# A change to a kernel

A Trainium2 kernel in raw Bass. Each change is traced through the code before it is run; then its result is given, and at the end why.

## The inputs

From the reference program:

~~~python
D_MODEL = 1024
BATCH = 1
SEQ = 512
DEPTH = 2
CHUNK = 64
Q_BLOCK = 128
N_MIXERS = 3
D_FF = 2816
EPS = 1e-6
A_HEADS = 8
A_KV_HEADS = 2
A_GROUP = A_HEADS // A_KV_HEADS
A_HEAD_DIM = 128
IDX_HEADS = 8
IDX_DIM = 64
TOPK_MAX = 256
A_SIZES = (A_HEADS * A_HEAD_DIM, A_KV_HEADS * A_HEAD_DIM, A_KV_HEADS * A_HEAD_DIM, IDX_HEADS * IDX_DIM, IDX_DIM, IDX_HEADS)
B_HEADS = 8
B_HEAD_DIM = 128
B_SIZES = (B_HEADS * B_HEAD_DIM, B_HEADS * B_HEAD_DIM, B_HEADS * B_HEAD_DIM, B_HEADS, B_HEADS * B_HEAD_DIM)
C_HEADS = 4
C_KEY_DIM = D_MODEL // 2
C_VAL_DIM = D_MODEL
C_HK = C_KEY_DIM // C_HEADS
C_HV = C_VAL_DIM // C_HEADS
C_GATE_RANK = 16
C_GATE_TAU = 16.0
C_SIZES = (C_KEY_DIM, C_KEY_DIM, C_VAL_DIM, C_VAL_DIM, C_GATE_RANK)
N_A = len(range(0, DEPTH, N_MIXERS))
N_B = len(range(1, DEPTH, N_MIXERS))
N_C = len(range(2, DEPTH, N_MIXERS))
kernel_name = "hybrid_dsa_fox_gla_macaron_adaln"
_drawn_inputs = setup_inputs
def setup_inputs(seed: int = 0) -> dict:
    key = jax.random.key(seed)
    ks = jax.random.split(key, 24)
    nrm = lambda k, shape, s: jax.random.normal(k, shape, jnp.float32) * s
    D = D_MODEL
    return {
        "x": nrm(ks[0], (BATCH, SEQ, D), 1.0),
        "c": nrm(ks[1], (BATCH, D), 1.0),
        "mod_w": nrm(ks[2], (DEPTH, D, 9 * D), 0.5 * D ** -0.5),
        "mod_b": nrm(ks[3], (DEPTH, 9 * D), 0.02),
        "ffn1_w_gu": nrm(ks[4], (DEPTH, D, 2 * D_FF), D ** -0.5),
        "ffn1_w_down": nrm(ks[5], (DEPTH, D_FF, D), D_FF ** -0.5),
        "ffn2_w_gu": nrm(ks[6], (DEPTH, D, 2 * D_FF), D ** -0.5),
        "ffn2_w_down": nrm(ks[7], (DEPTH, D_FF, D), D_FF ** -0.5),
        "post_gain": 1.0 + nrm(ks[8], (DEPTH, D), 0.02),
        "dsa_w_in": nrm(ks[9], (N_A, D, sum(A_SIZES)), D ** -0.5),
        "dsa_q_gain": 1.0 + nrm(ks[10], (N_A, A_HEAD_DIM), 0.02),
        "dsa_k_gain": 1.0 + nrm(ks[11], (N_A, A_HEAD_DIM), 0.02),
        "dsa_w_out": nrm(ks[12], (N_A, A_HEADS * A_HEAD_DIM, D), (A_HEADS * A_HEAD_DIM) ** -0.5),
        "fox_w_in": nrm(ks[13], (N_B, D, sum(B_SIZES)), D ** -0.5),
        "fox_f_bias": jax.random.uniform(ks[14], (N_B, B_HEADS), jnp.float32, 1.0, 4.0),
        "fox_q_gain": 1.0 + nrm(ks[15], (N_B, B_HEAD_DIM), 0.02),
        "fox_k_gain": 1.0 + nrm(ks[16], (N_B, B_HEAD_DIM), 0.02),
        "fox_w_out": nrm(ks[17], (N_B, B_HEADS * B_HEAD_DIM, D), (B_HEADS * B_HEAD_DIM) ** -0.5),
        "gla_w_in": nrm(ks[18], (N_C, D, sum(C_SIZES)), D ** -0.5),
        "gla_w_gate_up": nrm(ks[19], (N_C, C_GATE_RANK, C_KEY_DIM), C_GATE_RANK ** -0.5),
        "gla_b_gate": nrm(ks[20], (N_C, C_KEY_DIM), 0.1),
        "gla_o_gain": 1.0 + nrm(ks[21], (N_C, C_HV), 0.02),
        "gla_w_out": nrm(ks[22], (N_C, C_VAL_DIM, D), C_VAL_DIM ** -0.5),
    }
def setup_inputs(seed=0):
    import zlib
    import numpy as np
    out = dict(_drawn_inputs(seed))
    spreads = {}
    factors = {'dsa_q_gain': 8.0, 'dsa_k_gain': 8.0, 'fox_q_gain': 21.596, 'fox_k_gain': 8.0}
    for name, (base, spread) in spreads.items():
        noise = np.random.default_rng([zlib.crc32(name.encode()), seed]).standard_normal(out[name].shape)
        drawn = base * np.exp(spread * noise) if base else spread * noise
        out[name] = __import__('jax').numpy.asarray(drawn.astype(out[name].dtype))
    for name, factor in factors.items():
        out[name] = (out[name] * factor).astype(out[name].dtype)
    return out
~~~

## The kernel

This version passes the check below. Parts that the changes do not touch are left out, as marked.

~~~python
from contextlib import ExitStack
import concourse.bass as bass
from concourse import mybir
from concourse.alu_op_type import AluOpType as ALU
F32 = mybir.dt.float32
F32R = mybir.dt.float32r
BF16 = mybir.dt.bfloat16
ACT = mybir.ActivationFunctionType
P = 128
D = 1024
SEQ = 512
KT = D // P
NB = SEQ // P
# ... lines 14 to 16 left out
EPS = 1e-6
HEADS = 8
# ... lines 19 to 28 left out
TAKEN = -3e38
RING = 4
MODC = 512
MOD_COLS = 9 * D // P
# ... lines 33 to 38 stand in the diff
FFN_UNITS = 2 * FF_TILES + 3 * KT
DSA_UNITS = 5 + 2 * KV_HEADS + HEADS + KT
FOX_UNITS = 1 + 4 * HEADS + KT
FFN_BASE = [0, FFN_UNITS + DSA_UNITS, 2 * FFN_UNITS + DSA_UNITS, 3 * FFN_UNITS + DSA_UNITS + FOX_UNITS]
# ... lines 43 to 58 left out
def build(nc, x, c, mod_w, mod_b, ffn1_w_gu, ffn1_w_down, ffn2_w_gu, ffn2_w_down, post_gain,
# ... lines 60 to 62 left out
    with ctx:
        def sb(name, shape, dt=F32):
            return ctx.enter_context(nc.sbuf_tensor(name, shape, dt))
        def sem(name):
            return ctx.enter_context(nc.semaphore(name))
# ... lines 68 to 70 left out
        xT = sb("xT", [P, KT, SEQ])
        h_hi = sb("h_hi", [P, KT, SEQ], F32R)
        h_lo = sb("h_lo", [P, KT, SEQ], F32R)
        hid_hi = sb("hid_hi", [P, KT, SEQ], F32R)
        hid_lo = sb("hid_lo", [P, KT, SEQ], F32R)
        mod_raw = sb("mod_raw", [P, 2, 2, MODC])
        mod_acc = sb("mod_acc", [P, MODC])
        act_tmp = sb("act_tmp", [P, 2, SEQ])
        dve_tmp = sb("dve_tmp", [P, 2, SEQ])
# ... lines 80 to 85 stand in the diff
        ones = sb("ones", [P, P])
        minus_half = sb("minus_half", [P, NB * HEADS])
        modb = sb("modb", [P, 2 * MOD_COLS])
        modc = sb("modc", [P, 2 * MOD_COLS])
        cols = sb("cols", [P, 28])
        cond = sb("cond", [P, KT])
        scale1 = sb("scale1", [P, KT])
# ... lines 93 to 95 left out
        var = sb("var", [P, 2, NB * HEADS])
        rstd = sb("rstd", [P, 2, NB * HEADS])
# ... lines 98 to 104 left out
        qk = sb("qk", [P, 4, SEQ], F32R)
# ... lines 106 to 111 left out
        def piece(at, n):
            return arena[:, at:at + n]
        x_in = piece(0, NB * D).rearrange("p (b n) -> p b n", b=NB)
        rows = piece(4096, 128)
        modb_rows = piece(4224, 256).rearrange("p (l n) -> p l n", l=2)
        y_out = piece(0, NB * D).rearrange("p (b n) -> p b n", b=NB)
        mod_row = [ssum[0:1, :], sq[0:1, 0, :]]
        first_acc = [mod_acc, piece(4480, MODC)]
# ... lines 120 to 122 left out
        x_slot = [tiles_of(piece(2 * MODC * s, 2 * MODC)) for s in range(NB)]
        raw_slot = [mod_raw[:, s, :, :] for s in range(2)]
        spare_slot = tiles_of(piece(4992, 2 * MODC))
        mod_slots = (raw_slot + [wraw_slot[2], wraw_slot[3]]
                     + [wraw_slot[0], wraw_slot[1], act_tmp[:, :, :], spare_slot]
                     + [dve_tmp[:, :, :]] + x_slot
                     + [raw_slot[1], act_tmp[:, :, :], spare_slot])
        mask = piece(0, KEYS)
        iq = piece(1280, 4 * SEQ).rearrange("p (t n) -> p t n", t=4)
        relu = piece(3328, 2 * SEQ).rearrange("p (t n) -> p t n", t=2)
        ikx = piece(4352, SEQ)
        ikd = piece(4864, SEQ)
# ... lines 135 to 140 stand in the diff
        fox_nb = piece(2560, 2 * SEQ).rearrange("p (t n) -> p t n", t=2)
        fox_S = [piece(3584, KEYS), piece(4864, KEYS)]
        cum = piece(4864, SEQ)
        cum_hi, cum_lo = hid_hi[0:HEADS, KT - 1, :], hid_lo[0:HEADS, KT - 1, :]
        bank = [ctx.enter_context(nc.psum_tensor(f"bank{i}", [P, SEQ], F32)) for i in range(8)]
        S_BANK, T_BANK, KV_BANK, STAT, RB, MODB, OB, VB = (4, 5), (6, 2), (2, 3), 3, 6, 5, 7, 4
        K_BANK = (2, 6)
        raw_in = [sem(f"raw_in{s}") for s in range(RING)]
        hi_ready, lo_ready, unit_done, evicted = sem("hi_ready"), sem("lo_ready"), sem("unit_done"), sem("evicted")
        x_load, small_load, const_ready, bf_ready = sem("x_load"), sem("small_load"), sem("const_ready"), sem("bf_ready")
        rows_turned, cols_ready, cond_ready = sem("rows_turned"), sem("cols_ready"), sem("cond_ready")
# ... lines 152 to 159 stand in the diff
        normed, h_rounded, h_ready = sem("normed"), sem("h_rounded"), sem("h_ready")
        act_out, hid_rounded, hid_ready = sem("act_out"), sem("hid_rounded"), sem("hid_ready")
        posted = sem("posted")
        linked = sem("linked")
        ik_spread, iw_turned, dots_done, relu_ready, relu_used = (
            sem("ik_spread"), sem("iw_turned"), sem("dots_done"), sem("relu_ready"), sem("relu_used"))
        qk_sq, qk_stat, k_rb, k_ready = sem("qk_sq"), sem("qk_stat"), sem("k_rb"), sem("k_ready")
        v_turned, v_rounded, v_ready = sem("v_turned"), sem("v_rounded"), sem("v_ready")
        q_rounded, qk_normed, qk_rounded = sem("q_rounded"), sem("qk_normed"), sem("qk_rounded")
        s_done, masked, negmax_ready, exp_done, p_ready = (
            sem("s_done"), sem("masked"), sem("negmax_ready"), sem("exp_done"), sem("p_ready"))
        p_turned, pt_rounded, pt_ready = sem("p_turned"), sem("pt_rounded"), sem("pt_ready")
# ... lines 172 to 177 stand in the diff
        def dn(f):
            return (ffn1_w_down, ffn2_w_down)[f % 2][f // 2]
        def blocks(w, r0, k, c0, n):
            return w[r0:r0 + k * P, bass.ds(c0, n)].rearrange("(k p) n -> p k n", p=P)
# ... lines 182 to 192 left out
        def _(sp):
# ... lines 194 to 220 left out
            for f in range(16):
# ... lines 222 to 225 left out
                if f == 14:
                    sp.wait_ge(mod_direct, 1)
# ... lines 228 to 244 left out
        def _(pool):
            pool.memset(ident[:, :], 0.0).then_inc(const_ready, 1)
            pool.memset(causal[:, :], 0.0).then_inc(const_ready, 1)
            pool.memset(ones[:, :], 1.0).then_inc(const_ready, 1)
# ... lines 249 to 254 left out
            def fill(c0, i, q):
                layer, col = c0 // MOD_CHUNKS, (c0 % MOD_CHUNKS) * MODC + i * MODC
                if 4 * c0 + q >= 18:
                    pool.wait_ge(mod_step, 2 * (4 * (c0 - PE_CHUNKS) + q - 1) + i * 8)
                pool.dma_start(mod_raw[:, q % 2, :, :], blocks(mod_w[layer], 2 * q * P, 2, col, MODC))\
# ... lines 260 to 263 left out
                        fill(c0, i, q)
            def job(j, n, at=0):
                pool.wait_ge(var_ready, j + 1)
                pool.tensor_tensor(rstd[:, j % 2, at:at + n], var[:, j % 2, at:at + n], minus_half[:, 0:n], ALU.pow)\
                    .then_inc(rstd_ready, 1)
            job(0, 4)
            pool.wait_ge(mod_step, 16)
            pool.wait_ge(mod_direct, 2)
            for q in range(4):
                fill(4, 0, q)
            chunks(5, 16)
            job(1, 4)
            pool.wait_ge(evicted, DSA_BASE + 5)
            pool.dma_start(ikd[64:128, :], ikx[0:64, :]).then_inc(ik_spread, 16)
            pool.dma_start(act_tmp[0:8, 0, :], ikx[64:72, :]).then_inc(ik_spread, 16)
            job(2, 8)
            def lo(n):
                pool.wait_ge(hi_ready, n + 1)
                pool.tensor_tensor(wlo[:, n % RING, :, :], wraw[:, n % RING, :, :],
                                   whi[:, n % RING, :, :].bitcast(F32), ALU.subtract).then_inc(lo_ready, 1)
            pool.wait_ge(lo_ready, DSA_BASE + 12)
            for j in range(HEADS):
                if j == HEADS - 1:
                    job(3, NB * EARLY)
                lo(DSA_BASE + 12 + j)
# ... lines 289 to 294 left out
            chunks(28, 36)
            job(8, 4)
            for j in range(HEADS):
                job(9 + j, 8)
# ... lines 299 to 304 stand in the diff
            def hi(s, i=0):
                if s >= UNITS:
                    return
                act.wait_ge(raw_in[s % RING], 16 * (s // RING + 1) + 16 * i)
                if s >= RING:
                    act.wait_ge(unit_done, s - RING + 1 + RING * i)
                act.activation(whi[:, s % RING, :, :], wraw[:, s % RING, :, :], ACT.Copy).then_inc(hi_ready, 1)
# ... lines 312 to 322 stand in the diff
                for k in range(KT):
                    act.wait_ge(normed, KT * v + k + 1)
                    act.activation(h_hi[:, k, :], dve_tmp[:, k % 2, :], ACT.Identity, bias=modc[:, sh + k:sh + k + 1],
                                   scale=1.0).then_inc(h_rounded, 1)
            def ffn(f, st):
                for t, (f0, k) in enumerate(THIRDS):
                    up, down = third_units(f, t)
                    def up_body(up, i, h0):
                        for q in range(2):
# ... lines 332 to 339 left out
                            act.activation(hid_hi[:, bass.ds(i * 2 + h0 + q, 1), :], dve_tmp[:, q:q + 1, :], ACT.Copy)\
# ... lines 341 to 347 left out
                            up_body(up, i, 0)
                    if t < 2:
                        with act.Fori(0, 2) as i:
                            for q in range(4):
# ... lines 352 to 361 stand in the diff
                slot = J % len(S)
                sb_ = S[slot][:, BOFF[b]:BOFF[b] + (b + 1) * P]
                act.activation(sb_, sb_, ACT.Exp, bias=negmax[:, slot, b:b + 1], scale=1.0,
                               accum_out=rowsum[:, slot, b:b + 1]).then_inc(exp_done, 1)
# ... lines 366 to 371 left out
            act.dma_start(rows[0:8, :], c[0, :].rearrange("(k p) -> k p", p=P)).then_inc(c_load, 16)
            act.wait_ge(c_turned, 1)
            act.activation(cond[:, :], bank[RB][:, 0:KT], ACT.Silu).then_inc(cond_ready, 1)
# ... lines 375 to 381 left out
            for k in range(KT):
                act.wait_ge(xt_done, k + 1)
                act.activation(xT[:, k, :], bank[k % 4][:, :], ACT.Copy).then_inc(xt_copied, 1)
            for k in range(KT):
                act.wait_ge(xt_copied, k + 1)
                square(0, k)
            act.wait_ge(stat_done, 1)
            for r in range(PE_CHUNKS):
                act.wait_ge(mod_direct, r + 1)
                act.activation(mod_row[r], bank[r][0:1, :], ACT.Copy).then_inc(row_ready, 1)
# ... lines 392 to 404 left out
            for g in range(KV_HEADS):
                act.wait_ge(unit_done, U + 6 + g)
                act.activation(sq[:, g, :], bank[(U + 5 + g) % 2][:, :], ACT.Square).then_inc(qk_sq, 1)
# ... lines 408 to 425 left out
            for j in range(HEADS):
# ... lines 427 to 429 left out
                act.activation(sq[:, j % 2, :], bank[n % 2][:, :], ACT.Square).then_inc(qk_sq, 1)
                act.activation(hid_hi[:, j, :], bank[n % 2][:, :], ACT.Copy, scale=cols[:, 24:25]).then_inc(q_rounded, 1)
# ... lines 432 to 436 left out
            for j in range(HEADS + 3):
# ... lines 438 to 441 left out
                        exps(j - 1, dsa_S, b)
                if j >= 3:
                    act.wait_ge(pv_done, j - 2)
                    act.activation(hid_hi[:, j - 3, :], bank[OB][:, :], ACT.Copy).then_inc(hid_rounded, 1)
# ... lines 446 to 454 stand in the diff
            U = FOX_BASE
            act.wait_ge(unit_done, U + 1)
            hi(U + 4)
            act.wait_ge(fz_ready, 1)
            z_small = dve_tmp[0:HEADS, 1, :]
            act.activation(z_small, z_small, ACT.Exp).then_inc(ls_ready, 1)
            act.wait_ge(ls_ready, 1)
            act.activation(z_small, z_small, ACT.Ln, bias=ones[0:HEADS, 0:1], scale=1.0).then_inc(ls_ready, 1)
            def fox_units(j):
                n = U + 1 + 4 * j
                for q in range(2):
# ... lines 466 to 468 left out
                    act.activation(act_tmp[:, q, :], bank[(n + q) % 2][:, :], ACT.Square).then_inc(qk_sq, 1)
                    hi(n + q + 4)
                act.wait_ge(nb_done, j + 1)
                act.activation(fox_nb[:, j % 2, :], bank[OB][:, :], ACT.Copy).then_inc(nb_ready, 1)
# ... lines 473 to 485 left out
            for j in range(HEADS + 1):
# ... lines 487 to 493 left out
                if j:
                    act.wait_ge(gated, j)
                    act.activation(hid_hi[:, j - 1, :], dve_tmp[:, 1, :], ACT.Copy).then_inc(hid_rounded, 1)
# ... lines 497 to 506 left out
        def _(dve):
            links = [0]
            def link(ins):
                links[0] += 1
                ins.then_inc(linked, 1)
                dve.wait_ge(linked, links[0])
            def lo(s, i=0):
                if s >= UNITS:
                    return
                dve.wait_ge(hi_ready, s + 1 + RING * i)
                dve.tensor_tensor(wlo[:, s % RING, :, :], wraw[:, s % RING, :, :], whi[:, s % RING, :, :].bitcast(F32),
                                  ALU.subtract).then_inc(lo_ready, 1)
            def mod_add(acc, src, k, done):
                if k == 0:
                    ins = dve.tensor_scalar(acc, src, cond[:, 0:1], None, ALU.mult)
                else:
                    dve.wait_ge(mod_step, done)
                    ins = dve.scalar_tensor_tensor(out=acc, in0=src, scalar=cond[:, k:k + 1], in1=acc, op0=ALU.mult,
                                                   op1=ALU.add)
# ... lines 526 to 538 left out
                    mod_add(first_acc[ch][:, 0:MODC], mod_slots[f][:, k % 2, :], k, 8 * ch + k)
            def mod_keep(c0, i):
                dve.wait_ge(mod_summed, c0 + 1 + i)
                dve.tensor_tensor(modc[:, bass.ds(4 * c0 + i * 4, 4)], bank[MODB][:, 0:4],
# ... lines 543 to 551 stand in the diff
                link(dve.tensor_copy(root[:, j % 2, 0, 0:n], rstd[:, j % 2, 0:n]))
                dve.tensor_tensor(root[:, j % 2, 1, 0:n], rstd[:, j % 2, 0:n], root[:, j % 2, 0, 0:n].bitcast(F32),
# ... lines 554 to 569 stand in the diff
                    dve.scalar_tensor_tensor(out=h_lo[:, k, :], in0=dve_tmp[:, k % 2, :],
                                             scalar=modc[:, base + k:base + k + 1],
                                             in1=h_hi[:, k, :].bitcast(F32), op0=ALU.add, op1=ALU.subtract)\
                        .then_inc(h_ready, 1)
# ... lines 574 to 580 stand in the diff
                lower(KT - 1)
            def make_gate(layer, which):
                base = MOD_COLS * layer + 3 * KT * which + 2 * KT
                dve.wait_ge(mod_kept, (base + KT) // 4)
                link(dve.tensor_scalar(gate[:, :], modc[:, base:base + KT], 0.5, None, ALU.mult))
            def add_x(s, d, i, g):
                dve.wait_ge(unit_done, s + 1 + 4 * i)
                dve.scalar_tensor_tensor(out=xT[:, bass.ds(i * 4 + d, 1), :], in0=bank[s % 4][:, :].unsqueeze(1),
                                         scalar=g[:, bass.ds(i * 4 + d, 1)], in1=xT[:, bass.ds(i * 4 + d, 1), :],
                                         op0=ALU.mult, op1=ALU.add).then_inc(evicted, 1)
# ... lines 591 to 596 stand in the diff
                plan = mod_plan(f)
                for t, (f0, k) in enumerate(THIRDS):
                    up, down = third_units(f, t)
                    tile0 = HID_BASE[("ffn", f)] + f0
                    pair0 = PAIR_BASE[f] + f0
                    mod_up, mod_down = plan.get(("up", t)), plan.get(("down", t))
                    def up_body(i):
                        for q in range(2):
# ... lines 605 to 608 left out
                            dve.tensor_tensor(dve_tmp[:, q, :], act_tmp[:, q, :], bank[(s + 1) % 4][:, :], ALU.mult)\
                                .then_inc(evicted, 2)
                            lo(s + 4, i)
                            dve.wait_ge(hid_rounded, tile0 + q + 1 + 2 * i)
                            dve.tensor_tensor(hid_lo[:, bass.ds(i * 2 + q, 1), :], dve_tmp[:, q:q + 1, :],
                                              hid_hi[:, bass.ds(i * 2 + q, 1), :].bitcast(F32), ALU.subtract)\
                                .then_inc(hid_ready, 1)
                            lo(s + 5, i)
# ... lines 617 to 622 left out
                    if t < 2:
                        with dve.Fori(0, 2) as i:
                            for q in range(4):
# ... lines 626 to 628 left out
                                lo(down + q + 4, i)
                            if mod_down is not None:
                                mod_keep(mod_down, i)
                    else:
                        down_stats(down, st, gate)
            def post(st, layer):
                spread_rstd(st)
                for d in range(KT):
                    at = 8 + KT * layer + d
                    dve.scalar_tensor_tensor(out=xT[:, d, :], in0=xT[:, d, :], scalar=cols[:, at:at + 1],
                                             in1=bank[RB][:, :], op0=ALU.mult, op1=ALU.mult).then_inc(posted, 1)
            def mask_rows(J, S, b, bias, scale):
# ... lines 641 to 644 left out
                dve.tensor_tensor_reduce(out=S[slot][:, BOFF[b]:BOFF[b] + w], in0=bank[S_BANK[b % 2]][:, 0:w],
                                         in1=bias, scale=scale, scalar=-3e38, op0=ALU.add, op1=ALU.max,
                                         accum_out=rowmax[:, slot, b:b + 1]).then_inc(masked, 1)
            def negate_max(J, S):
                slot = J % len(S)
                dve.wait_ge(masked, NB * (J + 1))
                dve.tensor_scalar(negmax[:, slot, :], rowmax[:, slot, :], -1.0, None, ALU.mult)\
                    .then_inc(negmax_ready, 1)
            def invert_sums(J, S):
                slot = J % len(S)
                dve.wait_ge(exp_done, NB * (J + 1))
                link(dve.reciprocal(rowinv[:, slot, :], rowsum[:, slot, :]))
            def normalise(J, S, b):
                slot = J % len(S)
                sb_ = S[slot][:, BOFF[b]:BOFF[b] + (b + 1) * P]
                dve.tensor_scalar(sb_, sb_, rowinv[:, slot, b:b + 1], None, ALU.mult).then_inc(p_ready, 1)
# ... lines 661 to 674 left out
            for d in range(KT):
                add_sq(0, d)
            first_ops(1)
            spread_rstd(0)
            dve.wait_ge(rows_turned, 1)
            dve.tensor_copy(modb[:, :], bank[4][:, 32:32 + 2 * MOD_COLS])
            dve.tensor_copy(cols[:, :], bank[4][:, 0:28]).then_inc(cols_ready, 1)
# ... lines 682 to 703 stand in the diff
            ffn(0, 1)
            norm(1, 1, 0, 1)
            U = DSA_BASE
            for n in range(4):
                dve.wait_ge(unit_done, U + max(n + 1, 2))
                dve.tensor_copy(iq[:, n, :], bank[(U + n) % 2][:, :]).then_inc(evicted, 1)
                lo(U + 4 + n)
            dve.wait_ge(unit_done, U + 5)
            dve.tensor_copy(ikx[0:72, :], bank[(U + 4) % 2][0:72, :]).then_inc(evicted, 1)
            for g in range(KV_HEADS):
                dve.wait_ge(qk_sq, g + 1)
                dve.tensor_scalar(dsa_k[:, g, :], bank[(U + 5 + g) % 2][:, :], kgain[:, 0:1], None, ALU.mult)\
                    .then_inc(evicted, 1)
                lo(U + 8 + g)
            dve.wait_ge(iw_turned, 1)
            link(dve.tensor_scalar(iw[:, :], bank[T_BANK[0]][:, 0:NB * 8], float(IDX_HEADS * IDX_DIM) ** -0.5, None,
                                   ALU.mult))
            for m in range(3 * IDX_HEADS):
# ... lines 722 to 725 left out
                if head == 0:
                    ins = dve.tensor_scalar(sc, relu[:, m % 2, 0:w], iw[:, at:at + 1], None, ALU.mult)
                else:
                    dve.wait_ge(relu_used, m)
                    ins = dve.scalar_tensor_tensor(out=sc, in0=relu[:, m % 2, 0:w], scalar=iw[:, at:at + 1], in1=sc,
                                                   op0=ALU.mult, op1=ALU.add)
                ins.then_inc(relu_used, 1)
            lo(U + 10)
            link(dve.memset(mask[:, 0:P], 0.0))
            link(dve.memset(mask[0:CHUNK, P - CHUNK:P], MASKED))
            dve.wait_ge(qk_stat, 1)
            dve.tensor_scalar(var[:, 0, 0:8], bank[STAT][:, 0:8], 1.0, HD * EPS, ALU.mult, ALU.add)\
                .then_inc(var_ready, 1)
            def top_k(b, r0, r1):
                w = (b + 1) * P
                sc = mask[:, BOFF[b]:BOFF[b] + w]
                if r0 == 0:
                    link(dve.memset(mask[0:CHUNK, BOFF[b] + w - CHUNK:BOFF[b] + w], OUTSIDE))
                for r in range(r0, r1):
                    link(dve.max(top8[:, :], sc))
                    link(dve.match_replace(out=sc, in_to_replace=top8[:, :], in_values=sc, imm_value=TAKEN))
                if r1 == TOPK // 8:
                    link(dve.tensor_scalar(sc, sc, (TAKEN + OUTSIDE) / 2, MASKED, ALU.is_gt, ALU.mult))
            top_k(1, 0, 4)
            split_roots(2, 2 * NB)
            for g in range(KV_HEADS):
                dve.wait_ge(k_rb, g + 1)
                dve.tensor_tensor(dsa_k[:, g, :], dsa_k[:, g, :], bank[K_BANK[g]][:, :], ALU.mult)\
# ... lines 754 to 758 left out
            lo(U + 11)
            pieces = [(1, 4, 10), (1, 10, 16), (2, 0, 5), (2, 5, 10), (2, 10, 16), (3, 0, 4), (3, 4, 8), (3, 8, 12)]
            for j in range(HEADS):
                if j == EARLY + 1:
                    dve.wait_ge(qk_stat, 1 + EARLY)
                    dve.tensor_scalar(var[:, 1, 0:NB * EARLY], bank[STAT][:, 0:NB * EARLY], 1.0, HD * EPS, ALU.mult,
                                      ALU.add).then_inc(var_ready, 1)
# ... lines 766 to 768 left out
                dve.scalar_tensor_tensor(out=hid_lo[:, j, :], in0=bank[n % 2][:, :], scalar=cols[:, 24:25],
                                         in1=hid_hi[:, j, :].bitcast(F32), op0=ALU.mult, op1=ALU.subtract)\
# ... lines 771 to 773 left out
            dve.tensor_scalar(var[:, 0, NB * EARLY:], bank[STAT][:, NB * EARLY:NB * HEADS], 1.0, HD * EPS, ALU.mult,
                              ALU.add).then_inc(var_ready, 1)
            top_k(3, 14, 16)
            dve.wait_ge(rstd_ready, 4)
            for j in range(HEADS + 3):
                if j == EARLY:
                    dve.wait_ge(rstd_ready, 5)
# ... lines 781 to 784 left out
                for b in range(NB):
                    if j >= 3 and b < NB - 1:
                        split_pt(j - 3, b + 1)
                    if j < HEADS:
                        at = NB * j + b
                        mask_rows(j, dsa_S, b, mask[:, BOFF[b]:BOFF[b] + (b + 1) * P],
                                  rstd[:, int(j < EARLY), at:at + 1])
# ... lines 792 to 795 left out
                if j == 1:
# ... lines 797 to 799 left out
                    lo(U + 20)
                if j >= 3:
                    dve.wait_ge(hid_rounded, HID_BASE["dsa"] + j - 2)
                    dve.tensor_tensor(hid_lo[:, j - 3, :], bank[OB][:, :], hid_hi[:, j - 3, :].bitcast(F32),
                                      ALU.subtract).then_inc(hid_ready, 1)
# ... lines 805 to 814 stand in the diff
            z, z_small = dve_tmp[0:HEADS, 0, :], dve_tmp[0:HEADS, 1, :]
            dve.wait_ge(unit_done, U + 1)
            dve.memset(sq[0:HEADS, 0, :], 1.0)
            dve.tensor_scalar(z, bank[U % 2][0:HEADS, :], f_bias[:, 0:1], None, ALU.add).then_inc(evicted, 1)
            dve.wait_ge(evicted, U + 1)
            dve.scalar_tensor_tensor(out=z_small, in0=z, scalar=-1.0, in1=z, op0=ALU.mult, op1=ALU.min)\
                .then_inc(fz_ready, 1)
            lo(U + 4)
            dve.wait_ge(ls_ready, 2)
            link(dve.scalar_tensor_tensor(out=z, in0=z, scalar=0.0, in1=z_small, op0=ALU.min, op1=ALU.subtract))
            link(dve.tensor_tensor_scan(cum[0:HEADS, :], sq[0:HEADS, 0, :], z, 0.0, ALU.mult, ALU.subtract))
            link(dve.tensor_copy(cum_hi, cum[0:HEADS, :]))
            dve.tensor_tensor(cum_lo, cum[0:HEADS, :], cum_hi.bitcast(F32), ALU.subtract).then_inc(cum_ready, 1)
            def fox_units(j):
                n = U + 1 + 4 * j
                for q, g in enumerate((cols[:, 26:27], kgain[:, 1:2])):
# ... lines 831 to 833 left out
                    dve.tensor_scalar(fox_qk[:, q, :], bank[(n + q) % 2][:, :], g, None, ALU.mult).then_inc(evicted, 1)
                    lo(n + q + 4)
                dve.wait_ge(qk_stat, 10 + j)
                dve.tensor_scalar(var[:, (9 + j) % 2, 0:8], bank[STAT][:, 0:8], 1.0, HD * EPS, ALU.mult, ALU.add)\
                    .then_inc(var_ready, 1)
                split_roots(9 + j, 2 * NB)
                for q in range(2):
                    dve.wait_ge(k_rb, 3 + 2 * j + q)
                    dve.tensor_tensor(fox_qk[:, q, :], fox_qk[:, q, :], bank[KV_BANK[q]][:, :], ALU.mult)\
# ... lines 843 to 848 left out
                lo(n + 6)
                if j == 0:
                    lo(n + 7)
            fox_units(0)
            for j in range(HEADS + 1):
# ... lines 854 to 865 left out
                if 1 <= j < HEADS:
                    lo(U + 1 + 4 * j + 7)
                if j:
                    dve.wait_ge(pv_done, J)
                    dve.wait_ge(hid_ready, HID_BASE["fox"] + j - 1)
                    dve.tensor_tensor(dve_tmp[:, 1, :], bank[OB][:, :], fox_sig[:, (j - 1) % 2, :], ALU.mult)\
                        .then_inc(gated, 1)
                    dve.wait_ge(hid_rounded, HID_BASE["fox"] + j)
                    dve.tensor_tensor(hid_lo[:, j - 1, :], dve_tmp[:, 1, :], hid_hi[:, j - 1, :].bitcast(F32),
# ... lines 875 to 882 left out
            norm(5, 6, 1, 2)
            ffn(3, 7)
            post(7, 1)
# ... lines 886 to 890 left out
        def _(pe):
            def three(dst, s, k, hi_, lo_, first, last):
                w = s % RING
                pe.matmul(dst, whi[:, w, k, :], hi_, start=first, stop=False)
                pe.matmul(dst, whi[:, w, k, :], lo_, start=False, stop=False)
                return pe.matmul(dst, wlo[:, w, k, :], hi_, start=False, stop=last)
            def unit(s, i, dst, K, A_hi, A_lo, free, ready=None):
# ... lines 898 to 900 left out
                for k in range(K):
                    if ready is not None:
                        pe.wait_ge(hid_ready, ready + k + 1)
                    ins = three(dst, s, k, A_hi[:, k, :], A_lo[:, k, :], k == 0, k == K - 1)
# ... lines 905 to 915 left out
            def mod_sum(c0, i):
                pe.wait_ge(mod_step, 8 * (c0 - PE_CHUNKS + 1) + 8 * i)
                pe.wait_ge(mod_kept, c0 + i)
                for q in range(4):
                    ins = pe.matmul(bank[MODB][:, q:q + 1], mod_acc[:, q * P:(q + 1) * P], ones[:, 0:1], start=True,
                                    stop=True)
                ins.then_inc(mod_summed, 1)
            def first_sum(ch):
                pe.wait_ge(mod_step, 8 * (ch + 1))
                for q in range(4):
                    ins = pe.matmul(bank[MODB][:, 4 * ch + q:4 * ch + q + 1], first_acc[ch][:, q * P:(q + 1) * P],
                                    ones[:, 0:1], start=True, stop=True)
                ins.then_inc(mod_summed, 1)
            def first_direct(ch, tiles):
                for k in range(tiles):
                    f = 4 * FIRST_CHUNKS.index(ch) + k // 2
                    if k % 2 == 0:
                        pe.wait_ge(mod_first[f], 16)
                    ins = pe.matmul(bank[ch - 2][0:1, :], cond[:, k:k + 1], mod_slots[f][:, k % 2, :], start=(k == 0),
                                    stop=(k == tiles - 1))
                ins.then_inc(mod_direct, 1)
# ... lines 937 to 943 stand in the diff
                                    stop=(ch == 2))
                    if ch == 3:
                        ins = pe.matmul(dst, mod_acc[:, q * P:(q + 1) * P], ones[:, 0:1], start=False, stop=True)
                ins.then_inc(mod_summed, 1)
            def spread(dst, j, at):
                for b in range(NB):
                    for part in range(2):
                        column = root[:, j % 2, part, at + b:at + b + 1].broadcast_to([P, P])
                        ins = pe.matmul(dst[:, b * P:(b + 1) * P], column, ident_r[:, :], start=(part == 0),
# ... lines 953 to 969 stand in the diff
                    up, down = third_units(f, t)
                    mod_up, mod_down = plan.get(("up", t)), plan.get(("down", t))
                    def up_body(i, first):
                        for q in range(2):
# ... lines 974 to 1008 left out
            def pv(J, v):
                pe.wait_ge(pt_ready, NB * (J + 1))
                for t in range(NB):
                    cols_ = slice(TOFF[t], TOFF[t] + (NB - t) * P)
                    for n, (V, PT) in enumerate(((v_hi, pt_hi), (v_hi, pt_lo), (v_lo, pt_hi))):
                        ins = pe.matmul(bank[OB][:, t * P:SEQ], V[:, v, t, :], PT[:, cols_], start=(t == n == 0),
# ... lines 1015 to 1017 left out
            pe.wait_ge(c_load, 16)
            pe.transpose(bank[RB][:, 0:KT], rows[0:KT, :], ident[0:KT, 0:KT]).then_inc(c_turned, 1)
# ... lines 1020 to 1029 left out
            first_direct(2, KT)
            stat(0)
            pe.wait_ge(small_load, 16 * 8)
            pe.transpose(bank[4][:, 0:28], rows[0:28, :], ident[0:28, 0:28])
            for l in range(2):
                ins = pe.transpose(bank[4][:, 32 + MOD_COLS * l:32 + MOD_COLS * (l + 1)], modb_rows[0:MOD_COLS, l, :],
                                   ident[0:MOD_COLS, 0:MOD_COLS])
# ... lines 1037 to 1043 stand in the diff
            U = DSA_BASE
            pair(U, 0, (U % 2, (U + 1) % 2), U, 1)
            for n in range(2, 7):
                unit(U + n, 0, bank[(U + n) % 2][:, :], KT, h_hi, h_lo, U + n - 1)
            pe.wait_ge(ik_spread, 32)
# ... lines 1049 to 1061 left out
            for g in range(KV_HEADS):
                for b in range(NB):
                    ins = pe.matmul(bank[STAT][:, NB * g + b:NB * g + b + 1], sq[:, g, b * P:(b + 1) * P],
                                    ones[:, 0:1], start=True, stop=True)
            ins.then_inc(qk_stat, 1)
            unit(U + 7, 0, bank[(U + 7) % 2][:, :], KT, h_hi, h_lo, U + 6)
            def dsa_q_stat(j):
                pe.wait_ge(qk_sq, 3 + j)
                if j == 0:
                    pe.wait_ge(var_ready, 3)
                if j == EARLY:
                    pe.wait_ge(var_ready, 4)
                for b in range(NB):
                    ins = pe.matmul(bank[STAT][:, NB * j + b:NB * j + b + 1], sq[:, j % 2, b * P:(b + 1) * P],
                                    ones[:, 0:1], start=True, stop=True)
                ins.then_inc(qk_stat, 1)
            for j in range(HEADS):
# ... lines 1079 to 1082 left out
                if j == 0:
                    pe.wait_ge(root_ready, 3)
                    for g in range(KV_HEADS):
                        spread(bank[K_BANK[g]], 2, NB * g).then_inc(k_rb, 1)
# ... lines 1087 to 1094 left out
            def score(dst, q_hi, q_lo, k_hi, k_lo, last):
                pe.matmul(dst, q_hi, k_hi, start=True, stop=False)
                pe.matmul(dst, q_hi, k_lo, start=False, stop=False)
                return pe.matmul(dst, q_lo, k_hi, start=False, stop=last)
# ... lines 1099 to 1120 left out
                heads(j, 3, lambda b: dsa_score(j, b), lambda t: turn_p(j - 3, dsa_S, t), pv_of)
            for d in range(KT):
                s = U + 17 + d
                unit(s, 0, bank[s % 4][:, :], KT, hid_hi, hid_lo, s - 1, HID_BASE["dsa"] if d == 0 else None)
# ... lines 1125 to 1131 stand in the diff
            pair(U, 0, (U % 2, (U + 1) % 2), U, 4)
            def fox_units(j):
                n = U + 1 + 4 * j
                if j:
# ... lines 1136 to 1142 left out
                pe.matmul(bank[OB][:, :], head, cum_hi, start=True, stop=False)
                pe.matmul(bank[OB][:, :], head, cum_lo, start=False, stop=True).then_inc(nb_done, 1)
                pe.wait_ge(qk_sq, 12 + 2 * j)
                for q in range(2):
                    for b in range(NB):
                        ins = pe.matmul(bank[STAT][:, NB * q + b:NB * q + b + 1], act_tmp[:, q, b * P:(b + 1) * P],
                                        ones[:, 0:1], start=True, stop=True)
                ins.then_inc(qk_stat, 1)
                unit(n + 2, 0, bank[n % 2][:, :], KT, h_hi, h_lo, n + 1)
                pe.wait_ge(root_ready, 8 + j)
                for q in range(2):
                    spread(bank[KV_BANK[q]], 9 + j, NB * q).then_inc(k_rb, 1)
# ... lines 1155 to 1161 left out
            def fox_score(j, b):
# ... lines 1163 to 1167 left out
                dst = bank[S_BANK[b % 2]]
                score(dst[:, 0:w], qk[:, 0, b * P:w], qk[:, 2, b * P:w], qk[:, 1, 0:w], qk[:, 3, 0:w], False)
                pe.matmul(dst[:, b * P:w], ident_b[:, :], causal[:, :], start=False, stop=True).then_inc(s_done, 1)
# ... lines 1171 to 1191 left out
            stat(6)
            ffn(3, 5)
            stat(7)
            for d in range(KT):
                pe.wait_ge(posted, KT + d + 1)
                if d >= 4:
                    pe.wait_ge((y_copied_a, y_copied_d)[d % 2], d // 2 - 1)
                for b in range(NB):
                    ins = pe.transpose(bank[d % 4][:, b * P:(b + 1) * P], xT[:, d, b * P:(b + 1) * P], ident[:, :])
# ... lines 1201 to 1206 left out
def kernel(**inputs):
# ... lines 1208 to 1217 left out
    args.append(nc.dram_tensor("out_0_dram", (1, SEQ, D), _mybir.dt.float32, kind="ExternalOutput").ap())
# ... lines 1219 to 1221 left out
~~~

## The check

Each version is built for the chip and then run in the instruction-level simulator with its race detector on. The run must end, and the outputs must be finite and agree with the reference within bounds. A version can fail by a data race, a semaphore race, a deadlock, NaN or inf, wrong values, a read of memory that it has not written, or a refusal by the build. The simulator fills memory that was never written with NaN and refuses most reads of bytes that still belong to an earlier tile. The race detector takes semaphore waits and drains, with what follows from them, as order. Queue order serves between TensorE's matmuls and transposes, except in the row-tile case below; on another engine it does not order a compute instruction's write after an earlier compute instruction's read, whatever the distance. It also counts as data races, when nothing orders them, two engines on one PSUM bank and 32-partition quadrant, reads included; two matmuls from different row tiles of one tiling mode into one bank and quadrant; and two Pool instructions in which different Q7 cores both read or both write the same 16 partitions, the cores being counted from each operand's start partition. A wait on an engine's compute instruction covers its earlier compute instructions. Most reads of SBUF or PSUM bytes last written under another tensor's name are refused, padding included.

## Change 1, to the kernel above

~~~diff
--- before.py
+++ after.py
@@ -33,6 +33,7 @@
 MOD_CHUNKS = 9 * D // MODC
 FIRST_CHUNKS = (0, 2, 1, 3)
 PE_CHUNKS = 2
+PE_TILES = 2
 BOFF = [0, 128, 384, 768]
 KEYS = 1280
 TOFF = [0, 512, 896, 1152]
@@ -80,6 +81,8 @@
         sq = sb("sq", [P, 2, SEQ])
         ssum = sb("ssum", [P, SEQ])
         ident = sb("ident", [P, P])
+        gain_scale = sb("gain_scale", [P, KT])
+        gain_sums = sb("gain_sums", [P, NB])
         ident_r = sb("ident_r", [P, P], F32R)
         ident_b = sb("ident_b", [P, P], BF16)
         causal = sb("causal", [P, P], BF16)
@@ -135,6 +138,7 @@
         dsa_k = piece(5376, 2 * SEQ).rearrange("p (t n) -> p t n", t=2)
         dsa_vT = piece(1280, 2 * SEQ).rearrange("p (t n) -> p t n", t=2)
         dsa_S = [piece(KEYS * (1 + n), KEYS) for n in range(4)]
+        gain_sum, gain_sq = piece(0, SEQ), piece(SEQ, 2 * SEQ).rearrange("p (t n) -> p t n", t=2)
         fox_qk = piece(0, 2 * SEQ).rearrange("p (t n) -> p t n", t=2)
         fox_vT = piece(1024, SEQ)
         fox_sig = piece(1536, 2 * SEQ).rearrange("p (t n) -> p t n", t=2)
@@ -152,8 +156,8 @@
         xt_done, xt_copied = sem("xt_done"), sem("xt_copied")
         mod_in = [sem(f"mod_in{s}") for s in range(2)]
         mod_first = [sem(f"mod_first{s}") for s in range(16)]
-        c_load, c_turned, mod_direct, row_ready, mod_half = (
-            sem("c_load"), sem("c_turned"), sem("mod_direct"), sem("row_ready"), sem("mod_half"))
+        c_load, c_turned, mod_direct, row_ready, mod_rest = (
+            sem("c_load"), sem("c_turned"), sem("mod_direct"), sem("row_ready"), sem("mod_rest"))
         mod_step, mod_summed, mod_kept = sem("mod_step"), sem("mod_summed"), sem("mod_kept")
         sq_ready, ssum_added, stat_done = sem("sq_ready"), sem("ssum_added"), sem("stat_done")
         var_ready, rstd_ready, root_ready, rb_ready = sem("var_ready"), sem("rstd_ready"), sem("root_ready"), sem("rb_ready")
@@ -172,6 +176,7 @@
         pv_done, gated = sem("pv_done"), sem("gated")
         fz_ready, ls_ready, cum_ready = sem("fz_ready"), sem("ls_ready"), sem("cum_ready")
         nb_done, nb_ready = sem("nb_done"), sem("nb_ready")
+        gsq_ready, gsum_added = sem("gsq_ready"), sem("gsum_added")
         y_turned, y_copied_a, y_copied_d, stored = sem("y_turned"), sem("y_copied_a"), sem("y_copied_d"), sem("stored")
         def gu(f):
             return (ffn1_w_gu, ffn2_w_gu)[f % 2][f // 2]
@@ -299,6 +304,8 @@
             job(17, 4)
             job(18, 4)
         NORM_JOB = [0, 1, 5, 6, 7, 8, 17, 18]
+        SUMS_BEFORE = [0, 1, 2, 3, 3, 4, 5, 6]
+        POST_RB = 4
         ROOTS_BEFORE = [0, 1, 3, 4, 5, 6, 15, 16]
         @block.scalar
         def _(act):
@@ -312,11 +319,11 @@
             def square(st, d):
                 if d == 0:
                     if st:
-                        act.wait_ge(stat_done, st)
+                        act.wait_ge(stat_done, SUMS_BEFORE[st])
                     act.activation(ssum[:, :], xT[:, 0, :], ACT.Square).then_inc(sq_ready, 1)
                 else:
                     if d >= 3:
-                        act.wait_ge(ssum_added, 6 * st + d - 2)
+                        act.wait_ge(ssum_added, 6 * SUMS_BEFORE[st] + d - 2)
                     act.activation(sq[:, d % 2, :], xT[:, d, :], ACT.Square).then_inc(sq_ready, 1)
             def round_h(v, layer, which):
                 sh = MOD_COLS * layer + 3 * KT * which
@@ -352,10 +359,17 @@
                                 hi(down + q + 4, i)
                     else:
                         down_stats(down, st)
+            def gain_square(d):
+                if d >= 3:
+                    act.wait_ge(gsum_added, d - 2)
+                dst = gain_sum if d == 0 else gain_sq[:, d % 2, :]
+                act.activation(dst, xT[:, d, :], ACT.Square, scale=cols[:, 8 + d:9 + d]).then_inc(gsq_ready, 1)
             def down_stats(down, st):
                 for d in range(KT):
                     act.wait_ge(evicted, down + d + 1)
                     square(st, d)
+                    if st == 3:
+                        gain_square(d)
                     hi(down + d + 4)
             def exps(J, S, b):
                 act.wait_ge(negmax_ready, J + 1)
@@ -446,9 +460,6 @@
             down_stats(U + 17, 2)
             round_h(2, 0, 2)
             ffn(1, 3)
-            for d in range(KT):
-                act.wait_ge(posted, d + 1)
-                square(4, d)
             round_h(3, 1, 0)
             ffn(2, 5)
             round_h(4, 1, 1)
@@ -543,9 +554,9 @@
                                   modb[:, bass.ds(4 * c0 + i * 4, 4)], ALU.add).then_inc(mod_kept, 1)
             def add_sq(st, d):
                 if 1 <= d <= 6:
-                    dve.wait_ge(sq_ready, KT * st + d + 1)
+                    dve.wait_ge(sq_ready, KT * SUMS_BEFORE[st] + d + 1)
                     if d >= 2:
-                        dve.wait_ge(ssum_added, 6 * st + d - 1)
+                        dve.wait_ge(ssum_added, 6 * SUMS_BEFORE[st] + d - 1)
                     dve.tensor_tensor(ssum[:, :], ssum[:, :], sq[:, d % 2, :], ALU.add).then_inc(ssum_added, 1)
             def split_roots(j, n):
                 dve.wait_ge(rstd_ready, j + 1)
@@ -554,16 +565,36 @@
                                   ALU.subtract).then_inc(root_ready, 1)
             def spread_rstd(st):
                 j = NORM_JOB[st]
-                dve.wait_ge(stat_done, st + 1)
+                dve.wait_ge(stat_done, SUMS_BEFORE[st] + 1)
                 dve.tensor_scalar(var[:, j % 2, 0:NB], bank[OB][:, 0:NB], 1.0 / D, EPS, ALU.mult, ALU.add)\
                     .then_inc(var_ready, 1)
                 split_roots(j, NB)
                 dve.wait_ge(rb_ready, st + 1)
-            def norm(v, st, layer, which):
+            def spread_both():
+                j, n = NORM_JOB[3] % 2, NORM_JOB[4] % 2
+                dve.wait_ge(stat_done, 4)
+                link(dve.tensor_scalar(gain_sums[:, :], bank[OB][:, NB:2 * NB], 1.0 / D, None, ALU.mult))
+                dve.tensor_scalar(var[:, j, 0:NB], bank[OB][:, 0:NB], 1.0 / D, EPS, ALU.mult, ALU.add)\
+                    .then_inc(var_ready, 1)
+                dve.wait_ge(rstd_ready, NORM_JOB[3] + 1)
+                link(dve.tensor_tensor(gain_sums[:, :], gain_sums[:, :], rstd[:, j, 0:NB], ALU.mult))
+                link(dve.tensor_tensor(gain_sums[:, :], gain_sums[:, :], rstd[:, j, 0:NB], ALU.mult))
+                dve.tensor_scalar(var[:, n, 0:NB], gain_sums[:, :], EPS, None, ALU.add).then_inc(var_ready, 1)
+                split_roots(NORM_JOB[3], NB)
+                dve.wait_ge(rstd_ready, NORM_JOB[4] + 1)
+                link(dve.tensor_tensor(rstd[:, n, 0:NB], rstd[:, n, 0:NB], rstd[:, j, 0:NB], ALU.mult))
+                split_roots(NORM_JOB[4], NB)
+                dve.wait_ge(rb_ready, 5)
+            def norm(v, st, layer, which, fused=False):
                 base = MOD_COLS * layer + 3 * KT * which
                 dve.wait_ge(mod_kept, (base + 2 * KT) // 4)
                 link(dve.tensor_scalar(scale1[:, :], modc[:, base + KT:base + 2 * KT], 1.0, None, ALU.add))
-                if st:
+                column = scale1
+                if fused:
+                    column = gain_scale
+                    link(dve.tensor_tensor(gain_scale[:, :], scale1[:, :], cols[:, 8:8 + KT], ALU.mult))
+                    spread_both()
+                elif st:
                     spread_rstd(st)
                 def lower(k):
                     dve.wait_ge(h_rounded, KT * v + k + 1)
@@ -574,7 +605,7 @@
                 for k in range(KT):
                     if k >= 2:
                         dve.wait_ge(h_ready, KT * v + k - 1)
-                    dve.scalar_tensor_tensor(out=dve_tmp[:, k % 2, :], in0=xT[:, k, :], scalar=scale1[:, k:k + 1],
+                    dve.scalar_tensor_tensor(out=dve_tmp[:, k % 2, :], in0=xT[:, k, :], scalar=column[:, k:k + 1],
                                              in1=bank[RB][:, :], op0=ALU.mult, op1=ALU.mult).then_inc(normed, 1)
                     if k:
                         lower(k - 1)
@@ -591,6 +622,12 @@
             def down_stats(down, st, g):
                 for d in range(KT):
                     add_sq(st, d - 1)
+                    if st == 3 and 2 <= d:
+                        dve.wait_ge(gsq_ready, d)
+                        if d > 2:
+                            dve.wait_ge(gsum_added, d - 2)
+                        dve.tensor_tensor(gain_sum, gain_sum, gain_sq[:, (d - 1) % 2, :], ALU.add)\
+                            .then_inc(gsum_added, 1)
                     add_x(down + d, d, 0, g)
                     lo(down + d + 4)
             def ffn(f, st):
@@ -682,22 +719,22 @@
             dve.wait_ge(cols_ready, 1)
             dve.tensor_scalar(kgain[:, 0:1], cols[:, 25:26], float(HD) ** 0.5, None, ALU.mult)
             link(dve.tensor_scalar(kgain[:, 1:2], cols[:, 27:28], float(HD) ** 0.5, None, ALU.mult))
-            for k in range(KT // 2, KT):
+            for k in range(PE_TILES, KT):
                 if k % 2 == 0:
                     dve.wait_ge(mod_first[12 + k // 2], 16)
                 src = mod_slots[12 + k // 2][:, k % 2, :]
-                if k == KT // 2:
+                if k == PE_TILES:
                     dve.wait_ge(mod_summed, 1)
                     ins = dve.tensor_scalar(mod_acc[:, :], src, cond[:, k:k + 1], None, ALU.mult)
                 else:
-                    dve.wait_ge(mod_half, k - KT // 2)
+                    dve.wait_ge(mod_rest, k - PE_TILES)
                     ins = dve.scalar_tensor_tensor(out=mod_acc[:, :], in0=src, scalar=cond[:, k:k + 1],
                                                    in1=mod_acc[:, :], op0=ALU.mult, op1=ALU.add)
-                ins.then_inc(mod_half, 1)
+                ins.then_inc(mod_rest, 1)
+            lo(0)
+            lo(1)
             dve.wait_ge(mod_summed, 4)
             dve.tensor_tensor(modc[:, 0:16], bank[MODB][:, 0:16], modb[:, 0:16], ALU.add).then_inc(mod_kept, 4)
-            lo(0)
-            lo(1)
             norm(0, 0, 0, 0)
             lo(2)
             lo(3)
@@ -805,10 +842,10 @@
             down_stats(U + 17, 2, modc[:, 5 * KT:6 * KT])
             norm(2, 2, 0, 2)
             ffn(1, 3)
-            post(3, 0)
+            norm(3, 3, 1, 0, fused=True)
             for d in range(KT):
-                add_sq(4, d)
-            norm(3, 4, 1, 0)
+                dve.scalar_tensor_tensor(out=xT[:, d, :], in0=xT[:, d, :], scalar=cols[:, 8 + d:9 + d],
+                                         in1=bank[POST_RB][:, :], op0=ALU.mult, op1=ALU.mult).then_inc(posted, 1)
             ffn(2, 5)
             norm(4, 5, 1, 1)
             U = FOX_BASE
@@ -937,7 +974,7 @@
             def row_to_columns(ch):
                 pe.wait_ge(row_ready, ch - 1)
                 if ch == 3:
-                    pe.wait_ge(mod_half, KT // 2)
+                    pe.wait_ge(mod_rest, KT - PE_TILES)
                 for q in range(4):
                     dst = bank[MODB][:, 4 * ch + q:4 * ch + q + 1]
                     ins = pe.matmul(dst, mod_row[ch - 2][:, q * P:(q + 1) * P], ones[0:1, 0:1], start=True,
@@ -953,17 +990,29 @@
                                         stop=(part == 1))
                 return ins
             def stat(st):
-                pe.wait_ge(ssum_added, 6 * (st + 1))
+                pe.wait_ge(ssum_added, 6 * (SUMS_BEFORE[st] + 1))
                 for b in range(NB):
                     pe.matmul(bank[OB][:, b:b + 1], ssum[:, b * P:(b + 1) * P], ones[:, 0:1], start=(b == 0),
                               stop=False, skip_group_check=True)
-                pe.wait_ge(sq_ready, KT * (st + 1))
+                if st == 3:
+                    pe.wait_ge(gsum_added, 6)
+                    for b in range(NB):
+                        pe.matmul(bank[OB][:, NB + b:NB + b + 1], gain_sum[:, b * P:(b + 1) * P], ones[:, 0:1],
+                                  start=False, stop=False, skip_group_check=True)
+                    pe.wait_ge(gsq_ready, KT)
+                    for b in range(NB):
+                        pe.matmul(bank[OB][:, NB + b:NB + b + 1], gain_sq[:, 1, b * P:(b + 1) * P], ones[:, 0:1],
+                                  start=False, stop=True, skip_group_check=True)
+                pe.wait_ge(sq_ready, KT * (SUMS_BEFORE[st] + 1))
                 for b in range(NB):
                     ins = pe.matmul(bank[OB][:, b:b + 1], sq[:, 1, b * P:(b + 1) * P], ones[:, 0:1], start=False,
                                     stop=True, skip_group_check=True)
                 ins.then_inc(stat_done, 1)
                 pe.wait_ge(root_ready, ROOTS_BEFORE[st] + 1)
-                spread(bank[RB], NORM_JOB[st], 0).then_inc(rb_ready, 1)
+                spread(bank[POST_RB if st == 3 else RB], NORM_JOB[st], 0).then_inc(rb_ready, 1)
+                if st == 3:
+                    pe.wait_ge(root_ready, ROOTS_BEFORE[4] + 1)
+                    spread(bank[RB], NORM_JOB[4], 0).then_inc(rb_ready, 1)
             def ffn(f, v):
                 plan = mod_plan(f)
                 for t, (f0, k) in enumerate(THIRDS):
@@ -1037,7 +1086,7 @@
             ins.then_inc(rows_turned, 1)
             row_to_columns(2)
             first_sum(1)
-            first_direct(3, KT // 2)
+            first_direct(3, PE_TILES)
             row_to_columns(3)
             ffn(0, 0)
             stat(1)
@@ -1125,7 +1174,6 @@
             stat(2)
             ffn(1, 2)
             stat(3)
-            stat(4)
             ffn(2, 3)
             stat(5)
             U = FOX_BASE
~~~

### Trace

1. The hunks, in order.
- Constant `PE_TILES = 2`.
- New SBUF tensors `gain_scale` [P,8] and `gain_sums` [P,4].
- `gain_sum` at arena 0..511 and `gain_sq` at 512..1535.
- Semaphore `mod_half` renamed `mod_rest`; new `gsq_ready` and `gsum_added`.
- `SUMS_BEFORE`, `POST_RB = 4`.
- ACT: `square` counts by `SUMS_BEFORE`; new `gain_square` in `down_stats` at st 3; the st 4 squares are removed.
- DVE: counts in `add_sq` and `spread_rstd`; new `spread_both`; fused `norm`; `gain_sum` adds in `down_stats`.
- DVE start: chunk 3 loop begins at k=2, and `lo(0)`, `lo(1)` move earlier.
- DVE: `post(3,0)` and the st 4 sums give way to fused `norm(3,3,...)` and a later scaling of xT.
- PE: `row_to_columns(3)` waits `mod_rest` 6; `stat(3)` makes both sums and both spreads; `first_direct(3, PE_TILES)`; `stat(4)` removed.

2. Counts of the chunk 3 split. `FIRST_CHUNKS.index(3)` is 3, so PE takes k=0,1 from f = 12. DVE takes k=2..7 from slots `12 + k // 2` = 13, 13, 14, 14, 15, 15. It waits `mod_first[13]`, `[14]` and `[15]`. The increments of `mod_rest` are six; the step waits are k-2 = 1..5, and PE waits KT - PE_TILES = 6. These counts close. The `mod_summed` 1 wait moves with k == PE_TILES, so `first_sum(0)` has read `mod_acc` before it is overwritten.

3. Which bytes does each slot name? `mod_slots` lists `raw_slot` 0,1 (indices 0,1), wraw 2,3 (2,3), wraw 0,1, `act_tmp`, `spare_slot` (4..7), `dve_tmp` (8), `x_slot` 0..3 (9..12), then `raw_slot[1]` (13), `act_tmp` (14) and `spare_slot` (15). So slot 13 is `mod_raw[:, 1, :, :]`. Its reader was PE (k=2,3 of the old `first_direct(3, 4)`); it is now DVE at k=2,3.

4. Who next writes `mod_raw[:, 1]`? Pool does: after `pool.wait_ge(mod_step, 16)` and `pool.wait_ge(mod_direct, 2)` comes `for q in range(4): fill(4, 0, q)`. For q=1, `fill` tests `4 * c0 + q >= 18`; 17 is below that, so no further wait is made. It then issues `pool.dma_start(mod_raw[:, q % 2, :, :], ...)` into slot 1. Does anything before it cover the DVE reads?
- `mod_direct` 2 is the increment at the end of `first_direct(3, PE_TILES)`. That function now waits only `mod_first[12]` and reads only slot 12. Before it on PE stand `row_to_columns(2)` (waits `row_ready` 1; the `mod_rest` wait is only for ch == 3), `first_sum(1)` (`mod_step` 16), the transposes (`small_load`) and `stat(0)` (`root_ready` 1).
- `mod_step` 16 comes from `first_ops(0)` and `first_ops(1)` on DVE. Both precede `spread_rstd(0)`, and the chunk 3 loop comes after that.
- `job(0, 4)` needs `var_ready` 1, issued in `spread_rstd(0)`, also before the loop.
- `row_ready` 1 is ACT's, after `mod_direct` 1 and `stat_done` 1; neither depends on `mod_rest`.
The first wait that carries the DVE reads is `pe.wait_ge(mod_rest, 6)` in `row_to_columns(3)`, which stands after the `mod_direct` 2 increment.

5. Could the DVE reads be ordered from the other side? DVE waits `mod_first[13]`, the arrival of the old data, and `mod_summed` 1. Neither orders a read before a later Pool DMA. The Trainium skill's page on DMA says that the ordering an author has is a semaphore wait made by the issuing engine. None from these reads reaches Pool. The q=1 fill writes `mod_raw[:,1]` unordered with the k=2 and k=3 DVE reads. On a late DVE schedule the reads would see chunk 4 rows. The fill of q=3 waits `mod_step` 2*(16+3-1)+0 = 36, which comes after the loop, so only q=1 is exposed. Previously PE's own reads of slot 13 preceded `mod_direct` 2, and the wait covered them.

6. Slots 14 and 15: SP's f == 14 waits `mod_direct` 1, covering PE's read of `act_tmp` for chunk 2. Their readers were already DVE. Slot 12 stays with PE.

7. Moved `lo(0)`, `lo(1)`: they need `hi_ready` 1 and 2. The ACT lines that issue `hi(0)` are left out, but `lo` touches only the weight ring and precedes only `mod_kept` 4. No printed line makes those `hi` calls depend on `mod_kept`. Nothing is found there.

8. Gain sums at st 3. ACT d=0 writes `gain_sum`, d=1..7 write `gain_sq[d%2]`. DVE at d=2 adds `gain_sq[1]` after `gsq_ready` 2, at d=4 adds slot 1 after 4, at d=7 adds slot 0 after 7: six increments. ACT at d=3 overwrites slot 1 after `gsum_added` 1, at d=7 after 5. PE waits `gsum_added` 6, then `gsq_ready` 8, and reads slot 1, the d=7 square. DVE at d=7 needs ACT's d=6 square, which needs `evicted` of d=6 and `gsum_added` 4, both earlier on DVE. No cycle. ACT's first write of arena 0 follows `evicted` from DVE, behind the DSA mask reads; PE's reads of the probabilities precede the units that feed those evictions.

9. `stat(3)`. Only b=0 of the first columns uses start; `first_mm` clears the bits over bank 7, so columns 4..7 overwrite first and then add, as the Trainium skill's PSUM page states. Columns 0..3 keep their bits and accumulate. DVE reads the bank after `stat_done` 4.

10. `spread_both`. Jobs 6 and 7 use slots 0 and 1, with `var_ready` 7 and 8. Job 6's result is awaited before `gain_sums` is scaled twice; job 7 is released before it is awaited. Roots reach 5 and 6, matching `ROOTS_BEFORE` 4+1 and 5+1. `rb_ready` reaches 5, and st 5 then waits 6. The second root gives 1/rms of g·x·r times r, with `scale1 * gain` as column: the algebra is right. `stat_done` is 4 before st 5, matching `SUMS_BEFORE[5]`. Bank 4 is separate from bank 6; the printed FFN units use banks 0..3.

11. The xT scaling runs after the last normed read on DVE, and its reads by ACT's squares lie behind `stat_done` 4. `posted` rises by 8, so the final waits `KT + d + 1` still fit. `cols` was written long before, and the new vector operands are fp32 in SBUF or one PSUM input each.

12. Weighing. The fused norm closes. The fault met first is at kernel start: Pool's `fill(4, 0, 1)` into `mod_raw[:, 1]` against DVE's k=2,3 reads of `mod_slots[13]`, with `mod_direct` 2 no longer covering the reader. The missing order exists on every schedule, while stale values would depend on timing. The forecast is a data race.

Verdict before the run: it fails with a data race (chance of passing: 4 in 100).

### Result

The version failed with a data race.

~~~text
RaceCondition: Single-core race (core 0)
WRITE(mod_raw) without proper synchronization with prior op READ(mod_raw) which is DVE instruction #32, but this WRITE is only synchronized with DVE instructions through #27. The current op is SDMA packets on SWDGE queue 0 (qPoolDynamic) engines 0,1,2,3,4,5,6,7,8,9,10,11,12,13,14,15 (#1 on engine 0).
Prior Instruction I-3813 : DVE TensorScalarPtr wait:S[mod_summed]>=1 out=[dt.float32@mod_acc_set:[[512, 128], [1, 512]]] in=[dt.float32@mod_raw_set+1024:[[2048, 128], [1, 512]], dt.float32@cond_set+2:[[8, 128], [1, 1]]] op0=AluOpType.mult reverse0=False op1=AluOpType.bypass reverse1=False apply_transpose=False is_tensor_scalar_addr=False is_scalar_tensor_tensor=False is_tensor_tensor_scan=False negate_second_output=False  update:S[mod_rest]++1
Current Instruction I-1263 :  PL DMACopy out=[dt.float32@mod_raw_set+1024:[[2048, 128], [512, 2], [1, 512]]] in=[dt.float32@in_mod_w_dram_set+2361344:[[9216, 128], [1179648, 2], [1, 512]]] queue=qPoolDynamic mode=Copy oob_is_err=True cce_op=AluOpType.bypass single_packet=False ant_dge_precooked=False  update:S[mod_in1]+=16
~~~

## Trying a fix

Steps 3 to 5 found it: DVE instruction #32 is the k=2 read of `mod_slots[13]`, while Pool's q=1 write is ordered only through #27. Pool must also wait for `mod_rest` 2, covering k=2 and k=3; the q=3 fill's true count is 20.

~~~diff
--- before.py
+++ after.py
@@ -275,4 +275,5 @@
             pool.wait_ge(mod_step, 16)
             pool.wait_ge(mod_direct, 2)
+            pool.wait_ge(mod_rest, 2)
             for q in range(4):
                 fill(4, 0, q)
~~~

`mod_rest` 2 means both halves of `mod_raw[:, 1]` have been read, so the q=1 fill is ordered. No cycle appears: the DVE loop needs `rb_ready` 1, `rows_turned` 1 and `mod_summed` 1, and Pool's `job(0, 4)` already precedes the wait. Later increments follow the counted ones. The fused norm recounts clean, but left-out lines could hold a hidden fault, chiefly what Pool does between jobs 6 and 7. Chance of passing: 84 in 100.

The patched version passed the check.

The pass bears the cause out; the patched version was not run on a chip. The patch cures the fault and keeps `PE_TILES = 2`. "Pool must also wait for `mod_rest` 2" is too strong: by the printed lines that wait could replace the one for `mod_direct` 2, which no longer guards a read of `mod_raw`, or stand before the q = 1 fill alone. Where it stands, it also holds back q = 0, an overlap given up. The list of what the DVE loop needs left out the load behind `mod_first[13]`, which SP issues in left-out lines; that it does not wait in a cycle is shown by the pass, not by the printed code. The worry about jobs 6 and 7 guessed at left-out lines.

## Why change 1 failed

The check's rule decides it: a DMA write needs a wait, or what follows from one, that orders it after another engine's earlier read. Before the change PE read this slot ahead of its second `mod_direct` increment, and Pool's wait for that count protected the refill.

A chip is exposed as well. The Trainium skill's overview calls unsynchronised access to the same memory a real hazard, and a late DVE would multiply chunk 4's rows. Whether timing brings that about was not tried.

The trace in hindsight. The forecast was right. Step 4 decided it, and step 5 found no other order.

One number in step 5 is false: "waits `mod_step` 2*(16+3-1)+0 = 36". The code subtracts `PE_CHUNKS`: 2*(4*(4-2)+3-1) = 20. As 20 exceeds the 16 steps of the first two chunks, the conclusion that only q = 1 is exposed stands.

Step 7 rested on left-out `hi` lines, and step 4 took the place of `first_ops(0)` from lines not printed. The failing run stopped before the fused norm and the gain sums. The patched version ran through both and passed, which agrees with steps 8 to 11.

To carry over. When tiles of a staged load move from one engine to another, find which tile shares its buffer with a later write, and check that some wait, directly or through other waits, orders that write after the new reader's last read.
